# Feed-forward input projection rebuilt as a seven-product Winograd scheme, with new operand preparation, buffer tags and hidden-tile placement

A Trainium2 kernel in Tile, reviewed for correctness before it was run.

## The reference

~~~python
import math
import jax, jax.numpy as jnp
from jax import lax
import numpy as np
D_MODEL = 1024
BATCH = 1
SEQ = 512
DEPTH = 2
CHUNK = 64
QBLK = 128
POOL_WIDTH = D_MODEL
POOL_GROUPS = 4
POOL_GROUP = POOL_WIDTH // POOL_GROUPS
POOL_WINDOWS = (2, 4, 8, 16)
DIFF_QK_DIM = 128
DIFF_V_DIM = 2 * DIFF_QK_DIM
DIFF_HEADS = D_MODEL // DIFF_V_DIM
DIFF_QK_WIDTH = DIFF_HEADS * 2 * DIFF_QK_DIM
DIFF_V_WIDTH = DIFF_HEADS * DIFF_V_DIM
ROT_DIM = DIFF_QK_DIM // 4
ROPE_THETA = 500000.0
N_BRANCHES = 2
IN_WIDTH = POOL_WIDTH + 2 * DIFF_QK_WIDTH + DIFF_V_WIDTH + N_BRANCHES * D_MODEL
FFN_HIDDEN = -(-8 * D_MODEL // (3 * 256)) * 256
NORM_EPS = 1e-6
kernel_name = "hybrid_pool_diffattn_gated_block"
def rmsnorm(x, g):
    xf = x.astype(jnp.float32)
    y = xf * lax.rsqrt(jnp.mean(xf * xf, axis=-1, keepdims=True) + NORM_EPS)
    return (y * g.astype(jnp.float32)).astype(x.dtype)
def rotary_tables(seq, dtype):
    pos = jnp.arange(seq, dtype=jnp.float32)
    inv_freq = ROPE_THETA ** (-jnp.arange(0, ROT_DIM, 2, dtype=jnp.float32) / ROT_DIM)
    ang = pos[:, None] * inv_freq[None, :]
    return jnp.cos(ang).astype(dtype), jnp.sin(ang).astype(dtype)
def apply_partial_rotary(t, cos, sin):
    half = ROT_DIM // 2
    t1, t2, rest = t[..., :half], t[..., half:ROT_DIM], t[..., ROT_DIM:]
    return jnp.concatenate([t1 * cos - t2 * sin, t2 * cos + t1 * sin, rest], axis=-1)
def pool_mixer(u, w_pool, scale):
    b, s, _ = u.shape
    ug = u.reshape(b, s, POOL_GROUPS, POOL_GROUP)
    t_idx = jnp.arange(s, dtype=jnp.float32)[None, :, None]
    outs = []
    for gi, w in enumerate(POOL_WINDOWS):
        xg = ug[:, :, gi, :].astype(jnp.float32)
        c = jnp.cumsum(xg, axis=1)
        c_shift = jnp.pad(c, ((0, 0), (w, 0), (0, 0)))[:, :s]
        count = jnp.minimum(t_idx + 1.0, float(w))
        outs.append((c - c_shift) / count - xg)
    pooled = jnp.stack(outs, axis=2).astype(u.dtype)
    y = jnp.einsum('bsgc,gcd->bsgd', pooled, w_pool)
    return y.reshape(b, s, POOL_WIDTH) * scale
def diff_attention(q, k, v, lam):
    b, h, _, s, d = q.shape
    nblk = s // QBLK
    chunk_ids = jnp.arange(s) // CHUNK
    qb = q.reshape(b, h, 2, nblk, QBLK, d).transpose(3, 0, 1, 2, 4, 5)
    qc = chunk_ids.reshape(nblk, QBLK)
    scale = DIFF_QK_DIM ** -0.5
    neg = jnp.finfo(jnp.float32).min
    def one_block(args):
        qi, ci = args
        sc = jnp.einsum('bhcqd,bhckd->bhcqk', qi, k).astype(jnp.float32) * scale
        mask = ci[:, None] >= chunk_ids[None, :]
        p = jax.nn.softmax(jnp.where(mask, sc, neg), axis=-1)
        a = p[:, :, 0] - lam * p[:, :, 1]
        return jnp.einsum('bhqk,bhkv->bhqv', a.astype(v.dtype), v)
    out = lax.map(one_block, (qb, qc))
    return out.transpose(1, 2, 0, 3, 4).reshape(b, h, s, DIFF_V_DIM)
def setup_inputs(seed: int = 0) -> dict:
    key = jax.random.key(seed)
    ks = jax.random.split(key, 16)
    f32 = jnp.float32
    nrm = lambda k, shp, std: jax.random.normal(k, shp, f32) * std
    return {
        "x": jax.random.normal(ks[0], (BATCH, SEQ, D_MODEL), f32),
        "norm1_g": 1.0 + nrm(ks[1], (DEPTH, D_MODEL), 0.02),
        "w_in": nrm(ks[2], (DEPTH, D_MODEL, IN_WIDTH), D_MODEL ** -0.5),
        "q_norm_g": 1.0 + nrm(ks[3], (DEPTH, DIFF_QK_DIM), 0.02),
        "k_norm_g": 1.0 + nrm(ks[4], (DEPTH, DIFF_QK_DIM), 0.02),
        "lam_q1": nrm(ks[5], (DEPTH, DIFF_QK_DIM), 0.1),
        "lam_k1": nrm(ks[6], (DEPTH, DIFF_QK_DIM), 0.1),
        "lam_q2": nrm(ks[7], (DEPTH, DIFF_QK_DIM), 0.1),
        "lam_k2": nrm(ks[8], (DEPTH, DIFF_QK_DIM), 0.1),
        "subln_g": 1.0 + nrm(ks[9], (DEPTH, DIFF_V_DIM), 0.02),
        "pool_w": nrm(ks[10], (DEPTH, POOL_GROUPS, POOL_GROUP, POOL_GROUP), POOL_GROUP ** -0.5),
        "pool_scale": 1.0 + nrm(ks[11], (DEPTH, POOL_WIDTH), 0.02),
        "w_out": nrm(ks[12], (DEPTH, D_MODEL, D_MODEL), D_MODEL ** -0.5),
        "norm2_g": 1.0 + nrm(ks[13], (DEPTH, D_MODEL), 0.02),
        "w_ffn_in": nrm(ks[14], (DEPTH, D_MODEL, 2 * FFN_HIDDEN), D_MODEL ** -0.5),
        "w_ffn_out": nrm(ks[15], (DEPTH, FFN_HIDDEN, D_MODEL), FFN_HIDDEN ** -0.5),
    }
def reference(x, norm1_g, w_in, q_norm_g, k_norm_g, lam_q1, lam_k1, lam_q2, lam_k2,
              subln_g, pool_w, pool_scale, w_out, norm2_g, w_ffn_in, w_ffn_out):
    b, s, _ = x.shape
    cos, sin = rotary_tables(s, x.dtype)
    splits = np.cumsum([POOL_WIDTH, DIFF_QK_WIDTH, DIFF_QK_WIDTH, DIFF_V_WIDTH, D_MODEL]).tolist()
    for i in range(DEPTH):
        lam_init = 0.8 - 0.6 * math.exp(-0.3 * i)
        xn = rmsnorm(x, norm1_g[i])
        proj = xn @ w_in[i]
        u_pool, q, k, v, g_a, g_b = jnp.split(proj, splits, axis=-1)
        q = q.reshape(b, s, DIFF_HEADS, 2, DIFF_QK_DIM).transpose(0, 2, 3, 1, 4)
        k = k.reshape(b, s, DIFF_HEADS, 2, DIFF_QK_DIM).transpose(0, 2, 3, 1, 4)
        q = apply_partial_rotary(rmsnorm(q, q_norm_g[i]), cos, sin)
        k = apply_partial_rotary(rmsnorm(k, k_norm_g[i]), cos, sin)
        v = v.reshape(b, s, DIFF_HEADS, DIFF_V_DIM).transpose(0, 2, 1, 3)
        lam = (jnp.exp(jnp.sum(lam_q1[i].astype(jnp.float32) * lam_k1[i].astype(jnp.float32)))
               - jnp.exp(jnp.sum(lam_q2[i].astype(jnp.float32) * lam_k2[i].astype(jnp.float32)))
               + lam_init)
        o = diff_attention(q, k, v, lam)
        o = rmsnorm(o, subln_g[i]) * (1.0 - lam_init)
        attn_out = o.transpose(0, 2, 1, 3).reshape(b, s, DIFF_V_WIDTH)
        pool_out = pool_mixer(u_pool, pool_w[i], pool_scale[i])
        merged = jax.nn.sigmoid(g_a) * pool_out + jax.nn.sigmoid(g_b) * attn_out
        x = x + merged @ w_out[i]
        hn = rmsnorm(x, norm2_g[i])
        gate, up = jnp.split(hn @ w_ffn_in[i], 2, axis=-1)
        x = x + (jax.nn.silu(gate) * up) @ w_ffn_out[i]
    return x
_drawn_inputs = setup_inputs
def setup_inputs(seed=0):
    import zlib
    import numpy as np
    out = dict(_drawn_inputs(seed))
    spreads = {}
    factors = {'q_norm_g': 6.743,
     'k_norm_g': 6.864,
     'lam_k2': 4.866,
     'subln_g': 5.255,
     'pool_scale': 4.975,
     'norm2_g': 3.154}
    for name, (base, spread) in spreads.items():
        noise = np.random.default_rng([zlib.crc32(name.encode()), seed]).standard_normal(out[name].shape)
        drawn = base * np.exp(spread * noise) if base else spread * noise
        out[name] = __import__('jax').numpy.asarray(drawn.astype(out[name].dtype))
    for name, factor in factors.items():
        out[name] = (out[name] * factor).astype(out[name].dtype)
    return out
~~~

## The kernel before

This version passed the check below.

~~~python
import heapq
import math
from contextlib import ExitStack
import concourse.bass as bass
import concourse.tile as tile
from concourse import mybir
from concourse.masks import make_identity
from concourse._compat import with_exitstack
F32 = mybir.dt.float32
F32R = mybir.dt.float32r
AF = mybir.ActivationFunctionType
ALU = mybir.AluOpType
AX = mybir.AxisListType
PSUM = bass.MemoryType.PSUM
P = 128
D = 1024
S = 512
L = 2
NT = S // P
KD = D // P
QK = 128
VD = 256
CHUNK = 64
ROT = 32
HALF = ROT // 2
THETA = 500000.0
FF = 2816
EPS = 1e-6
WINDOWS = (2, 4, 8, 16)
MASKED = -3.0e38
ROUNDS = ((0, 8), (8, 16), (16, 22))
R_QG, R_LAM, R_SG = 0, 256, 768
ORDER = (3, 2, 1, 0)
HIDDEN_AT = {0: ("qk", 4), 4: ("v", 2), 6: ("u", 2), 8: ("m", 2), 10: ("qk", 4), 14: ("v", 2), 16: ("u", 2), 18: ("m", 2),
             20: ("qk", 4)}
QK_WAIT, SCORE_WAIT, PROB_WAIT, AV_WAIT, NORM_WAIT, MERGE_WAIT = 20400, 33600, 25200, 11400, 15000, 15000
def weight_plan():
    plan = []
    def block(name, layer, cols, k0=0, k1=KD):
        for k in range(k0, k1, 2):
            plan.append((name, layer, k, cols))
    def span(*parts):
        return [c for a, n in parts for c in range(a, a + n)]
    def qk(j):
        return span((1024 + 256 * j, 256), (2048 + 256 * j, 256))
    def vg(j):
        return span((3072 + 256 * j, 256), (5120 + 256 * j, 256))
    def ug(j):
        return span((256 * j, 256), (4096 + 256 * j, 256))
    for layer in range(L):
        def out(heads):
            for cb in range(2):
                for j in heads:
                    block("w_out", layer, span((512 * cb, 512)), 2 * j, 2 * j + 2)
        for i, j in enumerate(ORDER):
            block("w_in", layer, qk(j))
            if i >= 2:
                out(ORDER[i - 2:i - 1])
            block("w_in", layer, vg(j))
            if i:
                block("w_in", layer, ug(ORDER[i - 1]))
        block("w_in", layer, ug(ORDER[3]))
        out(ORDER[2:])
        def ffn_in(f):
            block("w_ffn_in", layer, span((P * f, 256), (FF + P * f, 256)))
        def ffn_out(f0, f1):
            for cb in range(2):
                block("w_ffn_out", layer, span((512 * cb, 512)), f0, f1)
        for r, (f0, f1) in enumerate(ROUNDS):
            for f in range(f0, f1, 2):
                ffn_in(f)
                if r and f == f0:
                    ffn_out(*ROUNDS[r - 1])
        ffn_out(*ROUNDS[-1])
    return plan
@with_exitstack
def trunk_kernel(
    ctx: ExitStack,
    tc: tile.TileContext,
    x: bass.AP,
    wts: bass.AP,
    pool_w: bass.AP,
    gains: bass.AP,
    rows: bass.AP,
    scales: bass.AP,
    tables: bass.AP,
    out: bass.AP,
):
    nc = tc.nc
    const = ctx.enter_context(tc.tile_pool(name="const", bufs=1))
    sb = ctx.enter_context(tc.tile_pool(name="sb", bufs=1))
    ps = ctx.enter_context(tc.tile_pool(name="ps", bufs=1, space=PSUM))
    def mm_ps():
        return ps.tile([P, 512], F32, name="mm", tag="mm", bufs=3)
    def s_ps():
        return ps.tile([P, 512], F32, name="sc", tag="sc", bufs=2)
    def tr_ps():
        return ps.tile([P, 512], F32, name="tr", tag="tr", bufs=2)
    oy = ps.tile([P, 2, VD], F32, name="oy", tag="oy")
    turns = [0]
    def o_ps():
        turns[0] += 1
        return oy[:, turns[0] % 2, :]
    res = [sb.tile([P, D], F32, name=f"res{t}", tag=f"res{t}") for t in range(NT)]
    ident = const.tile([P, P], F32, name="ident")
    mhalf = const.tile([P, 4], F32, name="mhalf")
    scale = const.tile([P, L * KD], F32, name="scale")
    tab = const.tile([P, 2 * NT * ROT + 4 * 16], F32, name="tab")
    cos_t = tab[:, :NT * ROT].rearrange("p (t r) -> p t r", t=NT)
    sin_t = tab[:, NT * ROT:2 * NT * ROT].rearrange("p (t r) -> p t r", t=NT)
    inv_t = tab[:, 2 * NT * ROT:].rearrange("p (j c) -> p j c", j=4)
    qkg = [const.tile([P, 2 * QK], F32, name=f"qkg{i}") for i in range(L)]
    sg = [const.tile([P, VD], F32, name=f"sg{i}") for i in range(L)]
    lams = [sb.tile([P, 2, 2, QK], F32, name="lv", tag="up", bufs=2) for i in range(L)]
    neglam = [const.tile([P, 1], F32, name=f"nl{i}") for i in range(L)]
    def spread(row):
        return row.partition_broadcast(P)
    def lambdas():
        for layer in range(L):
            lam_init = 0.8 - 0.6 * math.exp(-0.3 * layer)
            lv, nl = lams[layer], neglam[layer]
            lp = sb.tile([P, 2, QK], F32, name="lp", tag="qn", bufs=3)
            nc.vector.tensor_mul(lp, lv[:, :, 0, :], lv[:, :, 1, :])
            l2 = const.tile([P, 2], F32, name=f"l2{layer}")
            nc.vector.tensor_reduce(l2, lp, axis=AX.X, op=ALU.add)
            nc.scalar.activation(l2, l2, AF.Exp)
            nc.vector.tensor_sub(nl, l2[:, 1:2], l2[:, 0:1])
            nc.vector.tensor_scalar_add(nl, nl, -lam_init)
    plan = weight_plan()
    at = [0]
    def split(hi, lo, src):
        ins = nc.scalar.copy(hi, src)
        nc.vector.tensor_sub(lo, src, hi.bitcast(F32))
        return ins
    def split_half(hi, lo, src):
        nc.scalar.activation(hi, src, AF.Copy, scale=0.5)
        nc.vector.scalar_tensor_tensor(lo, src, 0.5, hi.bitcast(F32), op0=ALU.mult, op1=ALU.subtract)
    def piece(raw=None):
        i = at[0]
        at[0] += 1
        if raw is None:
            raw = sb.tile([P, 2, 512], F32, name="raw", tag="raw", bufs=3)
        nc.sync.dma_start(raw.rearrange("p a b -> p (a b)"), wts[i])
        hi = sb.tile([P, 2, 512], F32R, name="whi", tag="whi", bufs=8)
        lo = sb.tile([P, 2, 512], F32R, name="wlo", tag="wlo", bufs=8)
        split(hi, lo, raw)
        return [(hi[:, a, :], lo[:, a, :]) for a in range(2)]
    def wblock(n):
        return [pair for _ in range(n // 2) for pair in piece()]
    clock = [0]
    waiting = []
    count = [0]
    running = [False]
    def later(delay, what):
        heapq.heappush(waiting, (clock[0] + delay, count[0], what))
        count[0] += 1
    def run_due(done=None):
        if running[0]:
            return
        running[0] = True
        while waiting and (waiting[0][0] <= clock[0] if done is None else not done()):
            heapq.heappop(waiting)[2]()
        running[0] = False
        assert done is None or done()
    def product(acc, pairs):
        n = len(pairs)
        for i, ((ah, al), (bh, bl)) in enumerate(pairs):
            run_due()
            nc.tensor.matmul(acc, lhsT=ah, rhs=bh, start=i == 0, stop=False)
            nc.tensor.matmul(acc, lhsT=ah, rhs=bl, start=False, stop=False)
            nc.tensor.matmul(acc, lhsT=al, rhs=bh, start=False, stop=i == n - 1)
            clock[0] += 3 * acc.shape[-1]
    def transpose(dst, src):
        nc.tensor.transpose(dst, src, ident)
        clock[0] += 2 * P
    def rsqrt_mean(ss, n, width, times=(1.0,)):
        r = sb.tile([P, width], F32, name="r", tag="r", bufs=4)
        part = width // len(times)
        for i, f in enumerate(times):
            cs = slice(i * part, (i + 1) * part)
            nc.vector.tensor_scalar(r[:, cs], ss[:, cs], 1.0 / (n * f * f), EPS / (f * f), op0=ALU.mult, op1=ALU.add)
        nc.gpsimd.tensor_tensor(r, r, mhalf[:, :width], op=ALU.pow)
        return r
    def small(name, width=1):
        return sb.tile([P, width], F32, name=name, tag=name, bufs=4)
    ready = set()
    def need(*keys):
        run_due(lambda: all(k in ready for k in keys))
    def gain_row(i):
        g = sb.tile([P, D], F32, name="g", tag="tb")
        nc.sync.dma_start(g, spread(gains[i]))
        return [g[:, h * 512:(h + 1) * 512] for h in range(2)]
    def normed(key, t, xh, xl, g):
        xs = sb.tile([P, D], F32, name="xs", tag="mj", bufs=2)
        ss = small("ss")
        nc.scalar.activation(xs, res[t], AF.Square, accum_out=ss)
        r = rsqrt_mean(ss, D, 1)
        for half in range(2):
            cs = slice(half * 512, (half + 1) * 512)
            scaled = nc.vector.scalar_tensor_tensor(xs[:, cs], res[t][:, cs], r, g[half], op0=ALU.mult, op1=ALU.mult)
        def turn():
            for half in range(2):
                tp = tr_ps()
                for i in range(4):
                    k = half * 4 + i
                    transpose(tp[:, i * P:(i + 1) * P], xs[:, k * P:(k + 1) * P])
                tv = tp.rearrange("p (k c) -> p k c", k=4)
                ks = slice(half * 4, half * 4 + 4)
                copied = split(xh[:, ks, t * P:(t + 1) * P], xl[:, ks, t * P:(t + 1) * P], tv)
            ready.add((key, t))
            return copied
        if key == "x0" and not t:
            return scaled, turn
        later(NORM_WAIT, turn)
    def new_xT():
        xh = sb.tile([P, KD, S], F32R, name="xh", tag="xh")
        xl = sb.tile([P, KD, S], F32R, name="xl", tag="xl")
        return xh, xl
    def pair(name, tag, n):
        return [sb.tile([P, n, S], F32R, name=name + part, tag=tag, bufs=2) for part in "hl"]
    def rotate(qn, t):
        ca = cos_t[:, t, :].unsqueeze(1).broadcast_to([P, 4, ROT])
        m1 = sb.tile([P, 4, ROT], F32, name="m1", tag="m1", bufs=2)
        m2 = sb.tile([P, 4, ROT], F32, name="m2", tag="m2", bufs=2)
        nc.vector.tensor_mul(m1, qn[:, :, :ROT], ca)
        for a in range(2):
            sa = sin_t[:, t, a * HALF:(a + 1) * HALF].unsqueeze(1).broadcast_to([P, 4, HALF])
            b = (1 - a) * HALF
            nc.vector.tensor_mul(m2[:, :, a * HALF:(a + 1) * HALF], qn[:, :, b:b + HALF], sa)
        nc.vector.tensor_add(qn[:, :, :ROT], m1, m2)
    def token(t):
        return slice(t * P, (t + 1) * P)
    nc.scalar.dma_start(res[0], x[token(0), :])
    ones = const.tile([1, P], F32, name="ones")
    row = sb.tile([1, D], F32, name="row", tag="tb")
    nc.sync.dma_start(row, gains[0:1])
    make_identity(nc, ident)
    nc.gpsimd.memset(mhalf, -0.5)
    nc.vector.memset(ones, 1.0)
    g = [s_ps(), s_ps()]
    for h in range(2):
        nc.tensor.matmul(g[h], lhsT=ones, rhs=row[:, h * 512:(h + 1) * 512], start=True, stop=True)
    xh, xl = new_xT()
    scaled, turn0 = normed("x0", 0, xh, xl, g)
    raws = [sb.tile([P, 4, 512], F32, name="raw4", tag="qk", bufs=2) for _ in range(2)]
    raws = [raws[i // 2][:, i % 2 * 2:(i % 2 + 1) * 2, :] for i in range(4)]
    with tc.issue_after(scaled.ins):
        first = piece(raws[0])
    with tc.issue_after(turn0().ins):
        for i in range(1, 4):
            first += piece(raws[i])
            if i >= 2:
                nc.sync.dma_start(res[i - 1], x[token(i - 1), :])
                normed("x0", i - 1, xh, xl, g)
        nc.sync.dma_start(res[3], x[token(3), :])
        normed("x0", 3, xh, xl, g)
    nc.sync.dma_start(tab, tables)
    nc.sync.dma_start(scale, scales)
    for i in range(L):
        nc.sync.dma_start(qkg[i], spread(rows[i][R_QG:R_QG + 2 * QK]))
        nc.sync.dma_start(sg[i], spread(rows[i][R_SG:R_SG + VD]))
        nc.sync.dma_start(lams[i].rearrange("p a b c -> p (a b c)"), spread(rows[i][R_LAM:R_LAM + 4 * QK]))
    for layer in range(L):
        lam_init = 0.8 - 0.6 * math.exp(-0.3 * layer)
        def x_tok(t):
            return [(xh[:, k, token(t)], xl[:, k, token(t)]) for k in range(KD)]
        def x_all(t0=0, t1=NT):
            return [(xh[:, k, t0 * P:t1 * P], xl[:, k, t0 * P:t1 * P]) for k in range(KD)]
        def cut(pairs, c0, c1):
            return [(h[:, c0:c1], l[:, c0:c1]) for h, l in pairs]
        def attention(j, before, then):
            if before is not None:
                need(*((layer, before, "s", t) for t in range(NT)))
            qh, ql = pair("q", "qk", 4)
            mj = sb.tile([P, 2, S], F32, name="mj", tag="mj", bufs=2)
            def v_at(v, t):
                return v[:, t // 2, t % 2 * VD:(t % 2 + 1) * VD]
            def turn(t, qn):
                tp = tr_ps()
                for h in range(4):
                    transpose(tp[:, h * P:(h + 1) * P], qn[:, h, :])
                split(qh[:, :, token(t)], ql[:, :, token(t)], tp.rearrange("p (h c) -> p h c", h=4))
                later(SCORE_WAIT, lambda: scores(t))
            def scores(t):
                width = (t + 1) * P
                prob = []
                st = small("st", 2)
                mx = small("mx", 2)
                for c in range(2):
                    sc = s_ps()
                    product(sc[:, :width], [(
                        (qh[:, c, token(t)], ql[:, c, token(t)]), (qh[:, 2 + c, :width], ql[:, 2 + c, :width]))])
                    nc.vector.memset(sc[:CHUNK, width - CHUNK:width], MASKED)
                    nc.vector.tensor_reduce(mx[:, c:c + 1], sc[:, :width], axis=AX.X, op=ALU.max, negate=True)
                    pr = sb.tile([P, S], F32, name="pr", tag=f"pr{c}", bufs=2)
                    nc.scalar.activation(pr[:, :width], sc[:, :width], AF.Exp, bias=mx[:, c:c + 1], accum_out=st[:, c:c + 1])
                    prob.append(pr[:, :width])
                rc = small("rc", 2)
                nc.vector.reciprocal(rc, st)
                nc.vector.tensor_mul(rc[:, 1:2], rc[:, 1:2], neglam[layer])
                nc.vector.tensor_scalar_mul(prob[1], prob[1], rc[:, 1:2])
                nc.vector.scalar_tensor_tensor(prob[0], prob[0], rc[:, 0:1], prob[1], op0=ALU.mult, op1=ALU.add)
                later(PROB_WAIT, lambda: turn_prob(t, prob[0]))
                ready.add((layer, j, "s", t))
            def turn_prob(t, pr):
                tp = tr_ps()
                for k in range(t + 1):
                    transpose(tp[:, token(k)], pr[:, token(k)])
                ah = sb.tile([P, S], F32R, name="ah", tag="ah")
                al = sb.tile([P, S], F32R, name="al", tag="al")
                width = (t + 1) * P
                split(ah[:, :width], al[:, :width], tp[:, :width])
                later(AV_WAIT, lambda: weighted(t, ah, al))
            def weighted(t, ah, al):
                if (layer, j, "v", t) not in ready:
                    later(2400, lambda: weighted(t, ah, al))
                    return
                o = o_ps()
                product(o, [((ah[:, token(k)], al[:, token(k)]), (v_at(vh, k), v_at(vl, k))) for k in range(t + 1)])
                ss = small("sso")
                m = sb.tile([P, VD], F32, name="mt", tag="mt", bufs=3)
                nc.scalar.activation(m, o, AF.Square, accum_out=ss)
                r = rsqrt_mean(ss, VD, 1, (1.0 - lam_init,))
                nc.vector.scalar_tensor_tensor(m, o, r, sg[layer], op0=ALU.mult, op1=ALU.mult)
                nc.vector.scalar_tensor_tensor(m, tb[:, t, :], 1.0, m, op0=ALU.add, op1=ALU.mult)
                ready.add((layer, j, "o", t))
                later(MERGE_WAIT, lambda: turn_out(t, m))
            def turn_out(t, m):
                tp = tr_ps()
                for a in range(2):
                    transpose(tp[:, a * P:(a + 1) * P], m[:, a * P:(a + 1) * P])
                nc.scalar.copy(mj[:, :, token(t)], tp[:, :VD].rearrange("p (a c) -> p a c", a=2))
                ready.add((layer, j, "mj", t))
            w = wblock(KD) if layer or j != ORDER[0] else first
            for t in range(NT):
                need((f"x{layer}", t))
                acc = mm_ps()
                product(acc, list(zip(x_tok(t), w)))
                qn = sb.tile([P, 4, QK], F32, name="qn", tag="qn", bufs=3)
                ss = small("ss4", 4)
                for h in range(4):
                    nc.scalar.activation(qn[:, h, :], acc[:, h * QK:(h + 1) * QK], AF.Square, accum_out=ss[:, h:h + 1])
                r = rsqrt_mean(ss, QK, 4, (QK ** -0.5, 1.0))
                for h in range(4):
                    g = qkg[layer][:, h // 2 * QK:(h // 2 + 1) * QK]
                    nc.vector.scalar_tensor_tensor(
                        qn[:, h, :], acc[:, h * QK:(h + 1) * QK], r[:, h:h + 1], g, op0=ALU.mult, op1=ALU.mult)
                rotate(qn, t)
                later(QK_WAIT, lambda t=t, qn=qn: turn(t, qn))
                if not t and then is not None:
                    then()
            if before is not None:
                need(*((layer, before, "o", t) for t in range(NT)))
            vh, vl = pair("v", "v", 2)
            tb = sb.tile([P, NT, VD], F32, name="tb", tag="tb")
            w = wblock(KD)
            if not layer and j == ORDER[0]:
                lambdas()
            for t in range(NT):
                acc = mm_ps()
                product(acc, list(zip(x_tok(t), w)))
                split(v_at(vh, t), v_at(vl, t), acc[:, :VD])
                nc.scalar.activation(tb[:, t, :], acc[:, VD:], AF.Tanh, scale=0.5)
                ready.add((layer, j, "v", t))
            return mj
        def pool_weights(j):
            raw = sb.tile([P, 2, VD], F32, name="pwr", tag="raw", bufs=3)
            nc.scalar.dma_start(raw.rearrange("p a b -> p (a b)"), pool_w[layer, j])
            hi = sb.tile([P, 2, VD], F32R, name="pwh", tag="pwh")
            lo = sb.tile([P, 2, VD], F32R, name="pwl", tag="pwl")
            split(hi, lo, raw)
            return [(hi[:, a, :], lo[:, a, :]) for a in range(2)]
        def windowed(j, c, acc, uh, ul):
            window = WINDOWS[j]
            up = sb.tile([P, 16 + S], F32, name="up", tag="up", bufs=2)
            nc.vector.memset(up[:, :16], 0.0)
            nc.scalar.copy(up[:, 16:], acc)
            prev, step, n = up, 1, 0
            while step < window:
                cur = sb.tile([P, 16 + S], F32, name="us", tag=f"us{n % 2}")
                nc.vector.memset(cur[:, :16], 0.0)
                nc.vector.tensor_add(cur[:, 16:], prev[:, 16:], prev[:, 16 - step:16 + S - step])
                prev, step, n = cur, step * 2, n + 1
            head = sb.tile([P, 16], F32, name="head", tag="head", bufs=2)
            nc.vector.tensor_mul(head, prev[:, 16:32], inv_t[:, j, :])
            nc.vector.scalar_tensor_tensor(
                prev[:, 32:], prev[:, 32:], 1.0 / window, up[:, 32:], op0=ALU.mult, op1=ALU.subtract)
            nc.vector.tensor_sub(prev[:, 16:32], head, up[:, 16:32])
            split(uh[:, c, :], ul[:, c, :], prev[:, 16:])
        def merged(j, mj, mh, ml):
            w = wblock(KD)
            pw = pool_weights(j)
            uh, ul = pair("u", "u", 2)
            for c in range(2):
                acc = mm_ps()
                product(acc, list(zip(cut(w, c * P, (c + 1) * P), x_all())))
                windowed(j, c, acc, uh, ul)
            gates = []
            for c in range(2):
                acc = mm_ps()
                product(acc, list(zip(cut(w, VD + c * P, VD + (c + 1) * P), x_all())))
                ta = sb.tile([P, S], F32, name="ta", tag="ta", bufs=2)
                nc.scalar.activation(ta, acc, AF.Tanh, scale=0.5)
                gates.append(ta)
            need(*((layer, j, "mj", t) for t in range(NT)))
            for c in range(2):
                y = mm_ps()
                product(y, list(zip(cut(pw, c * P, (c + 1) * P), [(uh[:, a, :], ul[:, a, :]) for a in range(2)])))
                ta = gates[c]
                k = KD * layer + 2 * j + c
                nc.vector.scalar_tensor_tensor(ta, ta, 1.0, y, op0=ALU.add, op1=ALU.mult)
                nc.vector.scalar_tensor_tensor(ta, ta, scale[:, k:k + 1], mj[:, c, :], op0=ALU.mult, op1=ALU.add)
                split_half(mh[:, c, :], ml[:, c, :], ta)
        def add_out(pairs, t, cb, parts=1, store=False):
            n = 512 // parts
            for i in range(parts):
                here = mm_ps()[:, :n]
                product(here, [(a, (b[0][:, i * n:(i + 1) * n], b[1][:, i * n:(i + 1) * n])) for a, b in pairs])
                cs = slice(cb * 512 + i * n, cb * 512 + (i + 1) * n)
                nc.vector.tensor_add(res[t][:, cs], here, res[t][:, cs])
                if store:
                    nc.sync.dma_start(out[token(t), cs], res[t][:, cs])
        def project_out(heads, last):
            nonlocal xh, xl
            w = [wblock(2 * len(heads)) for cb in range(2)]
            if last:
                xh, xl = new_xT()
                g = gain_row(2 * layer + 1)
            for t in range(NT):
                for cb in range(2):
                    add_out([((ms[j][0][:, a, token(t)], ms[j][1][:, a, token(t)]), w[cb][2 * i + a])
                             for i, j in enumerate(heads) for a in range(2)], t, cb)
                if last:
                    normed(f"h{layer}", t, xh, xl, g)
        ms, mjs = {}, {}
        def mix(i):
            j = ORDER[i]
            if i == 2:
                need(*((layer, ORDER[3], "s", t) for t in range(NT)))
                ms[j] = pair("m", "qk", 4)
            else:
                ms[j] = pair("m", "m", 2)
            merged(j, mjs[j], *ms[j])
        for i, j in enumerate(ORDER):
            then = (lambda: project_out(ORDER[i - 2:i - 1], False)) if i >= 2 else None
            mjs[j] = attention(j, ORDER[i - 1] if i else None, then)
            if i:
                mix(i - 1)
        mix(3)
        project_out(ORDER[2:], True)
        hidden = {}
        def swiglu(f, gate, up):
            th = sb.tile([P, S], F32, name="th", tag=f"pr{f % 2}", bufs=2)
            nc.scalar.activation(th, gate, AF.Tanh, scale=0.5)
            nc.vector.scalar_tensor_tensor(th, th, 1.0, gate, op0=ALU.add, op1=ALU.mult)
            n = S // 2 if f == ROUNDS[-1][1] - 1 else S
            for c in range(0, S, n):
                cs = slice(c, c + n)
                nc.vector.scalar_tensor_tensor(th[:, cs], th[:, cs], 0.5, up[:, cs], op0=ALU.mult, op1=ALU.mult)
                split(hidden[f][0][:, cs], hidden[f][1][:, cs], th[:, cs])
        def ffn_in(f0):
            w = wblock(KD)
            if f0 in HIDDEN_AT:
                tag, n = HIDDEN_AT[f0]
                hh, hl = pair("f", tag, n)
                for i in range(n):
                    hidden[f0 + i] = (hh[:, i, :], hl[:, i, :])
            if f0 == 0:
                accs = [mm_ps(), mm_ps(), s_ps(), s_ps()]
                for h in range(2):
                    need(*((f"h{layer}", t) for t in range(2 * h, 2 * h + 2)))
                    for i in range(4):
                        c = (i % 2) * 2 + i // 2
                        product(accs[i][:, h * VD:(h + 1) * VD],
                                list(zip(cut(w, c * P, (c + 1) * P), x_all(2 * h, 2 * h + 2))))
                for i in range(2):
                    swiglu(i, accs[2 * i], accs[2 * i + 1])
                return
            for i in range(2):
                gate, up = mm_ps(), mm_ps()
                for acc, c in ((gate, i), (up, 2 + i)):
                    product(acc, list(zip(cut(w, c * P, (c + 1) * P), x_all())))
                swiglu(f0 + i, gate, up)
        def ffn_out(f0, f1, last):
            nonlocal xh, xl
            for cb in range(2):
                w = wblock(f1 - f0)
                if last and cb and layer + 1 < L:
                    xh, xl = new_xT()
                    g = gain_row(2 * layer + 2)
                for t in range(NT):
                    end = last and layer == L - 1
                    add_out([((hidden[f][0][:, token(t)], hidden[f][1][:, token(t)]), w[f - f0]) for f in range(f0, f1)],
                            t, cb, 2 if end and cb and t == NT - 1 else 1, end)
                    if last and cb and not end:
                        normed(f"x{layer + 1}", t, xh, xl, g)
        for r, (f0, f1) in enumerate(ROUNDS):
            for f in range(f0, f1, 2):
                ffn_in(f)
                if r and f == f0:
                    ffn_out(*ROUNDS[r - 1], False)
        ffn_out(*ROUNDS[-1], True)
    assert at[0] == len(plan) and not waiting
def constants():
    import numpy as np
    f = np.float32
    pos = np.arange(S, dtype=f)
    inv_freq = np.power(f(THETA), -np.arange(0, ROT, 2, dtype=f) / f(ROT)).astype(f)
    ang = pos[:, None] * inv_freq[None, :]
    cos, sin = np.cos(ang).astype(f), np.sin(ang).astype(f)
    def by_token(a):
        return a.reshape(NT, P, ROT).transpose(1, 0, 2).reshape(P, NT * ROT)
    a = by_token(np.concatenate([cos, cos], 1))
    b = by_token(np.concatenate([-sin, sin], 1))
    c = np.stack([f(1) / np.minimum(np.arange(16, dtype=f) + f(1), f(w)) for w in WINDOWS])
    c = np.broadcast_to(c.reshape(1, -1), (P, 64))
    return np.ascontiguousarray(np.concatenate([a, b, c], 1).astype(f))
def kernel(**inputs):
    import numpy as np
    import concourse.bacc as bacc
    from concourse.bass_utils import run_bass_kernel_spmd
    given = {k: np.asarray(v) for k, v in inputs.items()}
    plan = weight_plan()
    wts = np.empty((len(plan), P, 2, 512), np.float32)
    for i, (name, layer, k, cols) in enumerate(plan):
        part = given[name][layer][k * P:(k + 2) * P, cols]
        wts[i] = part.reshape(2, P, 512).transpose(1, 0, 2)
    pool_w = given["pool_w"].reshape(L, 4, 2, P, VD).transpose(0, 1, 3, 2, 4)
    gains = np.stack([given["norm1_g"], given["norm2_g"]], 1).reshape(L * 2, D)
    rows = np.concatenate(
        [given[n] for n in ("q_norm_g", "k_norm_g", "lam_q1", "lam_k1", "lam_q2", "lam_k2", "subln_g")], 1)
    arrays = {
        "in_x": given["x"].reshape(S, D),
        "in_wts": wts.reshape(len(plan), P, 1024),
        "in_pool_w": pool_w.reshape(L, 4, P, 2 * VD),
        "in_gains": gains,
        "in_rows": rows,
        "in_scales": given["pool_scale"].reshape(L * KD, P).T,
        "in_tables": constants(),
    }
    arrays = {k: np.ascontiguousarray(v) for k, v in arrays.items()}
    nc = bacc.Bacc("TRN2", target_bir_lowering=False, num_devices=1, dynamic_dma_scratch_size=1024)
    args = [nc.dram_tensor(k, v.shape, mybir.dt.from_np(v.dtype), kind="ExternalInput").ap() for k, v in arrays.items()]
    args.append(nc.dram_tensor("out_0", (S, D), F32, kind="ExternalOutput").ap())
    with tile.TileContext(nc) as tc:
        trunk_kernel(tc, *args)
    r = run_bass_kernel_spmd(nc, [arrays], core_ids=[0])
    return r.results[0]["out_0"].reshape(1, S, D)
~~~

## The change

The gate and up projections of the feed-forward layer are computed as a 2x2 block product with seven block multiplications instead of eight, which removes an eighth of the TensorE work there. Activations are laid out by `Quarters` into B blocks and their T combinations; `Ffn` forms the S combinations of the weights and combines the products through PSUM accumulation and VectorE adds. For unmodified weight blocks, an accumulating GpSimd DMA forms the low part, taking load off VectorE. The first two `Ffn` blocks are interleaved so that products on the first token half overlap the preparation of the second half.

~~~diff
--- before.py
+++ after.py
@@ -27,19 +27,19 @@
 FF = 2816
 EPS = 1e-6
 WINDOWS = (2, 4, 8, 16)
 MASKED = -3.0e38
+RAWS, SPLITS = 7, 6
 ROUNDS = ((0, 8), (8, 16), (16, 22))
 R_QG, R_LAM, R_SG = 0, 256, 768
 ORDER = (3, 2, 1, 0)
-HIDDEN_AT = {0: ("qk", 4), 4: ("v", 2), 6: ("u", 2), 8: ("m", 2), 10: ("qk", 4), 14: ("v", 2), 16: ("u", 2), 18: ("m", 2),
-             20: ("qk", 4)}
+HIDDEN_AT = {0: "u", 2: "m", 4: "pr", 6: "us", 8: "mj", 10: "u", 12: "m", 14: "pr", 16: "us", 18: "u", 20: "m"}
 QK_WAIT, SCORE_WAIT, PROB_WAIT, AV_WAIT, NORM_WAIT, MERGE_WAIT = 20400, 33600, 25200, 11400, 15000, 15000
 def weight_plan():
     plan = []
     def block(name, layer, cols, k0=0, k1=KD):
         for k in range(k0, k1, 2):
-            plan.append((name, layer, k, cols))
+            plan.append((name, layer, k, 2, cols))
     def span(*parts):
         return [c for a, n in parts for c in range(a, a + n)]
     def qk(j):
         return span((1024 + 256 * j, 256), (2048 + 256 * j, 256))
@@ -61,9 +61,11 @@
                 block("w_in", layer, ug(ORDER[i - 1]))
         block("w_in", layer, ug(ORDER[3]))
         out(ORDER[2:])
         def ffn_in(f):
-            block("w_ffn_in", layer, span((P * f, 256), (FF + P * f, 256)))
+            gate, up = span((P * f, 256)), span((FF + P * f, 256))
+            for k, cols in ((0, gate), (0, up), (4, up), (4, gate)):
+                plan.append(("w_ffn_in", layer, k, 4, cols))
         def ffn_out(f0, f1):
             for cb in range(2):
                 block("w_ffn_out", layer, span((512 * cb, 512)), f0, f1)
         for r, (f0, f1) in enumerate(ROUNDS):
@@ -138,14 +140,30 @@
     def piece(raw=None):
         i = at[0]
         at[0] += 1
         if raw is None:
-            raw = sb.tile([P, 2, 512], F32, name="raw", tag="raw", bufs=3)
+            raw = sb.tile([P, 2, 512], F32, name="raw", tag="raw", bufs=RAWS)
         nc.sync.dma_start(raw.rearrange("p a b -> p (a b)"), wts[i])
-        hi = sb.tile([P, 2, 512], F32R, name="whi", tag="whi", bufs=8)
-        lo = sb.tile([P, 2, 512], F32R, name="wlo", tag="wlo", bufs=8)
+        hi = sb.tile([P, 2, 512], F32R, name="whi", tag="whi", bufs=SPLITS)
+        lo = sb.tile([P, 2, 512], F32R, name="wlo", tag="wlo", bufs=SPLITS)
         split(hi, lo, raw)
         return [(hi[:, a, :], lo[:, a, :]) for a in range(2)]
+    def loaded():
+        i = at[0]
+        at[0] += 1
+        raw = sb.tile([P, 4, VD], F32, name="raw", tag="raw", bufs=RAWS)
+        nc.sync.dma_start(raw.rearrange("p a b -> p (a b)"), wts[i])
+        return i, raw
+    def parts(src, piece_no=None):
+        hi = sb.tile([P, 4, VD], F32R, name="whi", tag="whi", bufs=SPLITS)
+        lo = sb.tile([P, 4, VD], F32R, name="wlo", tag="wlo", bufs=SPLITS)
+        if piece_no is None:
+            split(hi, lo, src)
+        else:
+            nc.scalar.copy(hi, src)
+            nc.scalar.activation(lo, src, AF.Copy, scale=-1.0)
+            nc.gpsimd.dma_start(lo.rearrange("p a b -> p (a b)"), wts[piece_no], accum_op=ALU.add)
+        return hi, lo
     def wblock(n):
         return [pair for _ in range(n // 2) for pair in piece()]
     clock = [0]
     waiting = []
@@ -169,8 +187,19 @@
             nc.tensor.matmul(acc, lhsT=ah, rhs=bh, start=i == 0, stop=False)
             nc.tensor.matmul(acc, lhsT=ah, rhs=bl, start=False, stop=False)
             nc.tensor.matmul(acc, lhsT=al, rhs=bh, start=False, stop=i == n - 1)
             clock[0] += 3 * acc.shape[-1]
+    def pair_product(acc, a, b, start):
+        for i in range(2):
+            for k in range(4):
+                run_due()
+                ah, al = (x[:, k, i * P:(i + 1) * P] for x in a)
+                bh, bl = (x[:, k, :] for x in b)
+                nc.tensor.matmul(acc[:, i, :], lhsT=ah, rhs=bh, start=start and not i and not k, stop=False,
+                                 skip_group_check=True)
+                nc.tensor.matmul(acc[:, i, :], lhsT=ah, rhs=bl, start=False, stop=False, skip_group_check=True)
+                nc.tensor.matmul(acc[:, i, :], lhsT=al, rhs=bh, start=False, stop=i == 1 and k == 3, skip_group_check=True)
+                clock[0] += 3 * acc.shape[-1]
     def transpose(dst, src):
         nc.tensor.transpose(dst, src, ident)
         clock[0] += 2 * P
     def rsqrt_mean(ss, n, width, times=(1.0,)):
@@ -189,30 +218,70 @@
     def gain_row(i):
         g = sb.tile([P, D], F32, name="g", tag="tb")
         nc.sync.dma_start(g, spread(gains[i]))
         return [g[:, h * 512:(h + 1) * 512] for h in range(2)]
-    def normed(key, t, xh, xl, g):
+    def normed(key, t, xh, xl, g, into=None):
         xs = sb.tile([P, D], F32, name="xs", tag="mj", bufs=2)
         ss = small("ss")
         nc.scalar.activation(xs, res[t], AF.Square, accum_out=ss)
         r = rsqrt_mean(ss, D, 1)
         for half in range(2):
             cs = slice(half * 512, (half + 1) * 512)
             scaled = nc.vector.scalar_tensor_tensor(xs[:, cs], res[t][:, cs], r, g[half], op0=ALU.mult, op1=ALU.mult)
         def turn():
+            tvs = []
             for half in range(2):
                 tp = tr_ps()
                 for i in range(4):
                     k = half * 4 + i
                     transpose(tp[:, i * P:(i + 1) * P], xs[:, k * P:(k + 1) * P])
                 tv = tp.rearrange("p (k c) -> p k c", k=4)
-                ks = slice(half * 4, half * 4 + 4)
-                copied = split(xh[:, ks, t * P:(t + 1) * P], xl[:, ks, t * P:(t + 1) * P], tv)
+                tvs.append(tv)
+                if into is None:
+                    ks = slice(half * 4, half * 4 + 4)
+                    copied = split(xh[:, ks, t * P:(t + 1) * P], xl[:, ks, t * P:(t + 1) * P], tv)
+            if into is not None:
+                copied = into(t, tvs)
             ready.add((key, t))
             return copied
         if key == "x0" and not t:
             return scaled, turn
         later(NORM_WAIT, turn)
+    class Quarters:
+        def __init__(self):
+            four = [sb.tile([P, 4, 4, VD], F32R, name="xq" + p, tag="x" + p) for p in "hl"]
+            two = [sb.tile([P, 2, 4, VD], F32R, name="xr" + p, tag="qk", bufs=2) for p in "hl"]
+            one = [sb.tile([P, 4, VD], F32R, name="xt" + p, tag="v", bufs=2) for p in "hl"]
+            self.b11, self.b21, self.b22, self.t1 = ([x[:, i] for x in four] for i in range(4))
+            self.t2, self.t3 = ([x[:, i] for x in two] for i in range(2))
+            self.t4 = one
+            self.raw = {}
+        def put(self, t, tvs):
+            cs = slice(t % 2 * P, (t % 2 + 1) * P)
+            def out(to, src):
+                return split(to[0][:, :, cs], to[1][:, :, cs], src)
+            if t < 2:
+                for half, to in ((0, self.b11), (1, self.b21)):
+                    raw = sb.tile([P, 4, P], F32, name="xw", tag=f"pr{half}", bufs=2)
+                    nc.scalar.copy(raw, tvs[half])
+                    self.raw[t, half] = raw
+                    last = out(to, raw)
+                return last
+            r11, r21 = self.raw[t - 2, 0], self.raw[t - 2, 1]
+            def temp(tag, bufs):
+                return sb.tile([P, 4, P], F32, name="xd", tag=tag, bufs=bufs)
+            t1, t2, t3, t4 = temp("qn", 3), temp("qn", 3), temp("ta", 2), temp("ta", 2)
+            nc.vector.tensor_sub(t1, tvs[0], r11)
+            nc.vector.tensor_sub(t2, tvs[1], t1)
+            out(self.t2, t2)
+            out(self.t1, t1)
+            b22 = temp("qn", 3)
+            nc.scalar.copy(b22, tvs[1])
+            nc.vector.tensor_sub(t3, b22, tvs[0])
+            out(self.b22, b22)
+            out(self.t3, t3)
+            nc.vector.tensor_sub(t4, r21, t2)
+            return out(self.t4, t4)
     def new_xT():
         xh = sb.tile([P, KD, S], F32R, name="xh", tag="xh")
         xl = sb.tile([P, KD, S], F32R, name="xl", tag="xl")
         return xh, xl
@@ -376,9 +445,9 @@
             nc.vector.memset(up[:, :16], 0.0)
             nc.scalar.copy(up[:, 16:], acc)
             prev, step, n = up, 1, 0
             while step < window:
-                cur = sb.tile([P, 16 + S], F32, name="us", tag=f"us{n % 2}")
+                cur = sb.tile([P, 16 + S], F32, name="us", tag="us", bufs=2)
                 nc.vector.memset(cur[:, :16], 0.0)
                 nc.vector.tensor_add(cur[:, 16:], prev[:, 16:], prev[:, 16 - step:16 + S - step])
                 prev, step, n = cur, step * 2, n + 1
             head = sb.tile([P, 16], F32, name="head", tag="head", bufs=2)
@@ -419,20 +488,20 @@
                 cs = slice(cb * 512 + i * n, cb * 512 + (i + 1) * n)
                 nc.vector.tensor_add(res[t][:, cs], here, res[t][:, cs])
                 if store:
                     nc.sync.dma_start(out[token(t), cs], res[t][:, cs])
+        quarters = []
         def project_out(heads, last):
-            nonlocal xh, xl
             w = [wblock(2 * len(heads)) for cb in range(2)]
             if last:
-                xh, xl = new_xT()
+                quarters.append(Quarters())
                 g = gain_row(2 * layer + 1)
             for t in range(NT):
                 for cb in range(2):
                     add_out([((ms[j][0][:, a, token(t)], ms[j][1][:, a, token(t)]), w[cb][2 * i + a])
                              for i, j in enumerate(heads) for a in range(2)], t, cb)
                 if last:
-                    normed(f"h{layer}", t, xh, xl, g)
+                    normed(f"h{layer}", t, None, None, g, quarters[-1].put)
         ms, mjs = {}, {}
         def mix(i):
             j = ORDER[i]
             if i == 2:
@@ -448,40 +517,101 @@
                 mix(i - 1)
         mix(3)
         project_out(ORDER[2:], True)
         hidden = {}
-        def swiglu(f, gate, up):
-            th = sb.tile([P, S], F32, name="th", tag=f"pr{f % 2}", bufs=2)
+        def swiglu(to, h, gate, up):
+            th = sb.tile([P, 2, VD], F32, name="th", tag="tb", bufs=2)
             nc.scalar.activation(th, gate, AF.Tanh, scale=0.5)
             nc.vector.scalar_tensor_tensor(th, th, 1.0, gate, op0=ALU.add, op1=ALU.mult)
-            n = S // 2 if f == ROUNDS[-1][1] - 1 else S
-            for c in range(0, S, n):
-                cs = slice(c, c + n)
-                nc.vector.scalar_tensor_tensor(th[:, cs], th[:, cs], 0.5, up[:, cs], op0=ALU.mult, op1=ALU.mult)
-                split(hidden[f][0][:, cs], hidden[f][1][:, cs], th[:, cs])
+            nc.vector.scalar_tensor_tensor(th, th, 0.5, up, op0=ALU.mult, op1=ALU.mult)
+            cs = slice(h * VD, (h + 1) * VD)
+            for i in range(2):
+                split(to[i][0][:, cs], to[i][1][:, cs], th[:, i, :])
+        def hidden_pair(f0):
+            tag = HIDDEN_AT[f0]
+            if tag in ("u", "m", "mj"):
+                hh, hl = (sb.tile([P, 2, S], F32R, name="f" + part, tag=tag, bufs=2) for part in "hl")
+                return [(hh[:, i, :], hl[:, i, :]) for i in range(2)]
+            tags = (("pr0", 2), ("pr1", 2)) if tag == "pr" else (("up", 2), ("us", 2))
+            out = []
+            for tg, bufs in tags:
+                out.append([sb.tile([P, S], F32R, name="f" + part, tag=tg, bufs=bufs) for part in "hl"])
+            return out
+        class Ffn:
+            def __init__(self, f0):
+                q = quarters[-1]
+                n11, r11 = loaded()
+                _, r21 = loaded()
+                n22, r22 = loaded()
+                n12, r12 = loaded()
+                self.f0 = f0
+                s1 = sb.tile([P, 4, VD], F32, name="ws", tag="raw", bufs=RAWS)
+                a11 = parts(r11, n11)
+                nc.vector.tensor_add(s1, r21, r22)
+                nc.vector.tensor_sub(r21, r11, r21)
+                nc.vector.tensor_sub(r11, s1, r11)
+                s2 = parts(r11)
+                s1 = parts(s1)
+                a12 = parts(r12, n12)
+                nc.vector.tensor_sub(r12, r12, r11)
+                s3 = parts(r21)
+                s4 = parts(r12)
+                a22 = parts(r22, n22)
+                self.pairs = {1: (a11, q.b11), 2: (a12, q.b21), 3: (s4, q.b22), 4: (a22, q.t4), 5: (s1, q.t1), 6: (s2, q.t2),
+                              7: (s3, q.t3)}
+                self.to = hidden_pair(f0)
+                for i in range(2):
+                    hidden[f0 + i] = self.to[i]
+            def temp(self, tag, bufs=1):
+                return sb.tile([P, 2, VD], F32, name="c" + tag, tag=tag, bufs=bufs)
+            def p(self, n, acc, start=True):
+                pair_product(acc, *self.pairs[n], start)
+            def first(self):
+                self.a = s_ps().rearrange("p (i c) -> p i c", i=2)
+                self.p(1, self.a)
+                self.x1 = self.temp("qn", 3)
+                nc.scalar.copy(self.x1, self.a)
+            def second(self):
+                self.p(2, self.a, False)
+            def rest(self, second=False):
+                b, c = (mm_ps().rearrange("p (i c) -> p i c", i=2) for _ in range(2))
+                self.p(6, b)
+                x2 = self.temp("qn", 3)
+                nc.vector.tensor_add(x2, b, self.x1)
+                self.p(5, c)
+                p5 = self.temp("ah")
+                nc.scalar.copy(p5, c)
+                if second:
+                    self.second()
+                self.p(7, b, False)
+                x3 = self.temp("ta", 2)
+                nc.vector.tensor_add(x3, b, self.x1)
+                self.p(3, c, False)
+                c22 = self.temp("pwl")
+                nc.vector.tensor_add(c22, x3, p5)
+                c12 = self.temp("al")
+                nc.vector.tensor_add(c12, c, x2)
+                swiglu(self.to, 1, c12, c22)
+                d = tr_ps().rearrange("p (i c) -> p i c", i=2)
+                self.p(4, d)
+                c21 = self.temp("pwh")
+                nc.vector.tensor_add(c21, d, x3)
+                swiglu(self.to, 0, self.a, c21)
         def ffn_in(f0):
-            w = wblock(KD)
-            if f0 in HIDDEN_AT:
-                tag, n = HIDDEN_AT[f0]
-                hh, hl = pair("f", tag, n)
-                for i in range(n):
-                    hidden[f0 + i] = (hh[:, i, :], hl[:, i, :])
             if f0 == 0:
-                accs = [mm_ps(), mm_ps(), s_ps(), s_ps()]
-                for h in range(2):
-                    need(*((f"h{layer}", t) for t in range(2 * h, 2 * h + 2)))
-                    for i in range(4):
-                        c = (i % 2) * 2 + i // 2
-                        product(accs[i][:, h * VD:(h + 1) * VD],
-                                list(zip(cut(w, c * P, (c + 1) * P), x_all(2 * h, 2 * h + 2))))
-                for i in range(2):
-                    swiglu(i, accs[2 * i], accs[2 * i + 1])
-                return
-            for i in range(2):
-                gate, up = mm_ps(), mm_ps()
-                for acc, c in ((gate, i), (up, 2 + i)):
-                    product(acc, list(zip(cut(w, c * P, (c + 1) * P), x_all())))
-                swiglu(f0 + i, gate, up)
+                firsts = [Ffn(0), Ffn(2)]
+                need(*((f"h{layer}", t) for t in range(2)))
+                for x in firsts:
+                    x.first()
+                for x in firsts:
+                    x.second()
+                need(*((f"h{layer}", t) for t in range(2, 4)))
+                for x in firsts:
+                    x.rest()
+            elif f0 > 2:
+                x = Ffn(f0)
+                x.first()
+                x.rest(True)
         def ffn_out(f0, f1, last):
             nonlocal xh, xl
             for cb in range(2):
                 w = wblock(f1 - f0)
@@ -521,11 +651,11 @@
     from concourse.bass_utils import run_bass_kernel_spmd
     given = {k: np.asarray(v) for k, v in inputs.items()}
     plan = weight_plan()
     wts = np.empty((len(plan), P, 2, 512), np.float32)
-    for i, (name, layer, k, cols) in enumerate(plan):
-        part = given[name][layer][k * P:(k + 2) * P, cols]
-        wts[i] = part.reshape(2, P, 512).transpose(1, 0, 2)
+    for i, (name, layer, k, n, cols) in enumerate(plan):
+        part = given[name][layer][k * P:(k + n) * P, cols]
+        wts[i] = part.reshape(n, P, len(cols)).transpose(1, 0, 2).reshape(P, 2, 512)
     pool_w = given["pool_w"].reshape(L, 4, 2, P, VD).transpose(0, 1, 3, 2, 4)
     gains = np.stack([given["norm1_g"], given["norm2_g"]], 1).reshape(L * 2, D)
     rows = np.concatenate(
         [given[n] for n in ("q_norm_g", "k_norm_g", "lam_q1", "lam_k1", "lam_q2", "lam_k2", "subln_g")], 1)
~~~

## The check

The check is the build for the chip, then a run in the instruction-level simulator with its race detector on. The run must end, and the outputs must be finite and agree with the reference within bounds. The ways it can end:

A. it passes
B. a data race: two accesses to the same memory (SBUF, PSUM or DRAM) that nothing orders, a PSUM bank conflict among them
C. a semaphore race: a wait that different increments can meet, or an increment or clear that is not ordered with a wait and can change what the wait sees
D. deadlock or hang: instructions wait on each other for ever, whether the build finds the cycle, the simulator stops, or the run times out
E. NaN or inf turns up in an output or on the way
F. wrong values: finite, but they differ from the reference by more than the check allows
G. a read of memory that was never written or still holds another tile's data, or an access out of bounds
H. the build refuses the kernel: no space, an operand or instruction that the hardware rules do not allow, or a check of the builder such as low-precision accumulation
I. the chip stops the program with an error

## The review, before the run

**Algebra (safe).** The plan order `(0, gate), (0, up), (4, up), (4, gate)` matches r11, r21, r22, r12. S1 = r21+r22, S2 = S1-r11, S3 = r11-r21 and S4 = r12-S2. T1 = B12-B11, T2 = B22-T1, T3 = B22-B12 and T4 = B21-T2. The four outputs are P1+P2, x2+P5+P3, x3+P4 and x3+P5, which is Winograd's form with T4 negated. The host reshape to `(n, P, len(cols))` agrees with `raw` as `[P, 4, VD]`. The piece count still matches the plan.

**PSUM (safe).** Banks are 3 mm + 2 sc + 2 tr + 1 oy = 8. `pair_product` sets `start` only on the first matmul in the bank. That clears the bank's written-bits, so the second half overwrites and then accumulates. `self.p(2, self.a, False)` is ordered after the copy to `x1` by Tile. Each VectorE operation has at most one PSUM input.

**Low part by DMA (some doubt).** `lo` gets -hi from ScalarE, then `accum_op=ALU.add` from GpSimd. The Trainium skill's page "DMA: Bandwidth & Descriptors" allows both accumulate and cast only on that path, so the engine is right. Rounding of an fp32 source into an F32R destination is a small numeric risk.

**Slots of whi/wlo (safe if reordered).** There are six slots and seven pairs per `Ffn`. Steady consumption order P1, P6, P5, P2, P7, P3, P4 equals allocation order. For the first two blocks, a11 of `Ffn(2)` is the eighth tile. It needs P2 of `Ffn(0)` scheduled ahead of P1 of `Ffn(2)`, and that P2 is independent ready work. `raw` with seven slots also drains.

**Hidden tiles (safe).** u, m, pr and up/us serve round 0. mj holds 8-9, and the tags reused later follow the matching `ffn_out`.

**SBUF space and tag counts (doubtful).** Total use was about 228,064 bytes per partition against 229,376 - 1,024 = 228,352. 3+8+8 slots became 7+6+6, the same 19. But `th` asks for `tag="tb", bufs=2` while `tb`, `g` and `row` use the default 1. `pwr` still asks for `bufs=3` on `raw` against `RAWS` = 7. If a mismatch is refused, or the largest count wins, the build stops: a second 4,096-byte `tb` slot does not fit. If the first request wins, it fits.

**Slots of `qn` (least trust).** The tag has three slots. `first()` puts `self.x1 = self.temp("qn", 3)` there and holds it until `x3` in `rest()`. `put` for t >= 2 uses `qn` for t1, t2 and b22.

Code order follows from `clock`, relative to the start of the last `project_out`:
- Each t costs 2 x 4 x 1536 = 12,288, and each turn adds 2,048.
- `normed(2)` is queued at 38,912, so its turn is due at 53,912.
- `normed(3)` is queued at 53,248, so its turn is due at 68,248.
- P1 of `Ffn(0)` starts at 53,248. Turn 2 fires inside it, which is safe, and P1 ends at 61,440. x1 of `Ffn(0)` is then written.
- P1 of `Ffn(2)` ends at 67,584 and its x1 is written. Turn 3 has not fired.
- P2 of `Ffn(0)` reaches 68,352 at its second step, and turn 3 is emitted there.

Both x1 tiles now hold two `qn` slots. Turn 3's t1 takes the third. `nc.vector.tensor_sub(t2, tvs[1], t1)` needs a fourth while t1 is still its input. Neither x1 can be released before `rest()`, whose P6 needs `self.t2` including token block 3. That block comes from the blocked t2.

Reordering does not help, because tiles of a tag are first written in code order and both x1 tiles precede t1. Firing at `need(... range(2, 4))` would give the same cycle. Only firing before the second x1 would avoid it, and the turn is due 664 clock units after P1 of `Ffn(2)` ends.

**Other `qn` uses (safe).** In `rest()`, x1, x1 and x2 fit in three.

**Races and semaphores.** Tile orders all accesses, the accumulating DMA included.

Chances: A 0.12, B 0.01, C 0.01, D 0.52, E 0.01, F 0.04, G 0.02, H 0.26, I 0.01.

Forecast: D

## The result

The version was refused by the build.

~~~text
AssertionError: In a pool, same tags must have the same bufs, align_bytes and offset, but bufs 3 != 7 or align_bytes 32 != 32 or offset None != None for raw
  line 517, in trunk_kernel: mix(i - 1)
  line 512, in mix: merged(j, mjs[j], *ms[j])
  line 461, in merged: pw = pool_weights(j)
  line 436, in pool_weights: raw = sb.tile([P, 2, VD], F32, name="pwr", tag="raw", bufs=3)
~~~

## The repair

A later version passed the same check. Against the failing version:

~~~diff
--- before.py
+++ after.py
@@ -216,9 +216,10 @@
     def need(*keys):
         run_due(lambda: all(k in ready for k in keys))
     def gain_row(i):
-        g = sb.tile([P, D], F32, name="g", tag="tb")
-        nc.sync.dma_start(g, spread(gains[i]))
-        return [g[:, h * 512:(h + 1) * 512] for h in range(2)]
+        g = [sb.tile([P, 512], F32, name="g", tag="tb", bufs=2) for _ in range(2)]
+        for h in range(2):
+            nc.sync.dma_start(g[h], spread(gains[i][h * 512:(h + 1) * 512]))
+        return g
     def normed(key, t, xh, xl, g, into=None):
         xs = sb.tile([P, D], F32, name="xs", tag="mj", bufs=2)
         ss = small("ss")
@@ -301,7 +302,7 @@
         return slice(t * P, (t + 1) * P)
     nc.scalar.dma_start(res[0], x[token(0), :])
     ones = const.tile([1, P], F32, name="ones")
-    row = sb.tile([1, D], F32, name="row", tag="tb")
+    row = sb.tile([1, D], F32, name="row", tag="raw", bufs=RAWS)
     nc.sync.dma_start(row, gains[0:1])
     make_identity(nc, ident)
     nc.gpsimd.memset(mhalf, -0.5)
@@ -391,7 +392,7 @@
                 nc.scalar.activation(m, o, AF.Square, accum_out=ss)
                 r = rsqrt_mean(ss, VD, 1, (1.0 - lam_init,))
                 nc.vector.scalar_tensor_tensor(m, o, r, sg[layer], op0=ALU.mult, op1=ALU.mult)
-                nc.vector.scalar_tensor_tensor(m, tb[:, t, :], 1.0, m, op0=ALU.add, op1=ALU.mult)
+                nc.vector.scalar_tensor_tensor(m, tb[t // 2][:, t % 2, :], 1.0, m, op0=ALU.add, op1=ALU.mult)
                 ready.add((layer, j, "o", t))
                 later(MERGE_WAIT, lambda: turn_out(t, m))
             def turn_out(t, m):
@@ -421,7 +422,7 @@
             if before is not None:
                 need(*((layer, before, "o", t) for t in range(NT)))
             vh, vl = pair("v", "v", 2)
-            tb = sb.tile([P, NT, VD], F32, name="tb", tag="tb")
+            tb = [sb.tile([P, 2, VD], F32, name="tb", tag="tb", bufs=2) for _ in range(2)]
             w = wblock(KD)
             if not layer and j == ORDER[0]:
                 lambdas()
@@ -429,11 +430,11 @@
                 acc = mm_ps()
                 product(acc, list(zip(x_tok(t), w)))
                 split(v_at(vh, t), v_at(vl, t), acc[:, :VD])
-                nc.scalar.activation(tb[:, t, :], acc[:, VD:], AF.Tanh, scale=0.5)
+                nc.scalar.activation(tb[t // 2][:, t % 2, :], acc[:, VD:], AF.Tanh, scale=0.5)
                 ready.add((layer, j, "v", t))
             return mj
         def pool_weights(j):
-            raw = sb.tile([P, 2, VD], F32, name="pwr", tag="raw", bufs=3)
+            raw = sb.tile([P, 2, VD], F32, name="pwr", tag="raw", bufs=RAWS)
             nc.scalar.dma_start(raw.rearrange("p a b -> p (a b)"), pool_w[layer, j])
             hi = sb.tile([P, 2, VD], F32R, name="pwh", tag="pwh")
             lo = sb.tile([P, 2, VD], F32R, name="pwl", tag="pwl")
@@ -546,12 +547,13 @@
                 self.f0 = f0
                 s1 = sb.tile([P, 4, VD], F32, name="ws", tag="raw", bufs=RAWS)
                 a11 = parts(r11, n11)
+                a12 = None if f0 else parts(r12, n12)
                 nc.vector.tensor_add(s1, r21, r22)
                 nc.vector.tensor_sub(r21, r11, r21)
                 nc.vector.tensor_sub(r11, s1, r11)
                 s2 = parts(r11)
                 s1 = parts(s1)
-                a12 = parts(r12, n12)
+                a12 = a12 or parts(r12, n12)
                 nc.vector.tensor_sub(r12, r12, r11)
                 s3 = parts(r21)
                 s4 = parts(r12)
@@ -597,20 +599,16 @@
                 nc.vector.tensor_add(c21, d, x3)
                 swiglu(self.to, 0, self.a, c21)
         def ffn_in(f0):
-            if f0 == 0:
-                firsts = [Ffn(0), Ffn(2)]
-                need(*((f"h{layer}", t) for t in range(2)))
-                for x in firsts:
-                    x.first()
-                for x in firsts:
-                    x.second()
-                need(*((f"h{layer}", t) for t in range(2, 4)))
-                for x in firsts:
-                    x.rest()
-            elif f0 > 2:
-                x = Ffn(f0)
+            x = Ffn(f0)
+            if f0:
                 x.first()
                 x.rest(True)
+            else:
+                need(*((f"h{layer}", t) for t in range(2)))
+                x.first()
+                x.second()
+                need(*((f"h{layer}", t) for t in range(2, 4)))
+                x.rest()
         def ffn_out(f0, f1, last):
             nonlocal xh, xl
             for cb in range(2):
~~~

## Which parts matter

Each of these was run through the same check:

- only the part of the repair at lines 304 to 394 (from `row = sb.tile([1, D], F32, name="row", tag="tb")`) of the failing version: was refused by the build ("IndexError: too many indices for AP: access pattern is 2-dimensional, but 3 were indexed /   line 186, in product: run_due() /   line 180, in run_due: heapq.heappop(waiting)[2]()")
- only the part of the repair at lines 432 to 436 (from `nc.scalar.activation(tb[:, t, :], acc[:, VD:], AF.Tanh, scale=0.5)`) of the failing version: was refused by the build ("IndexError: too many indices for AP: access pattern is 2-dimensional, but 3 were indexed /   line 676, in kernel: trunk_kernel(tc, *args) /   line 515, in trunk_kernel: mjs[j] = attention(j, ORDER[i - 1] if i else None, then)")
- the repair without its part at lines 424 to 424 (from `tb = sb.tile([P, NT, VD], F32, name="tb", tag="tb")`) of the failing version: was refused by the build ("IndexError: too many indices for AP: access pattern is 2-dimensional, but 3 were indexed /   line 674, in kernel: trunk_kernel(tc, *args) /   line 516, in trunk_kernel: mjs[j] = attention(j, ORDER[i - 1] if i else None, then)")
- the repair without its part at lines 554 to 614 (from `a12 = parts(r12, n12)`) of the failing version: deadlocked ("DeadlockException: Deadlock detected! / Tile raw_4211 (needed by I-4212, InstDMACopy from kernel.py::154) is waiting for a slot of tag 'raw' (without tag= or offset=, a tile's tag is its name) of pool 'sb' (bufs=7); all of that tag's slots are held by raw_3697, raw_3699, raw_3701, raw_3703, raw_4207, raw_4209, ws_3705. / Tile whi_3718 (needed by I-3720, InstTensorCopy from kernel.py::134) is waiting for a slot of tag 'whi' (without tag= or offset=, a tile's tag is its name) of pool 'sb' (bufs=6); all of that tag's slots are held by whi_3668, whi_3672, wh")
- only the part of the repair at lines 219 to 221 (from `g = sb.tile([P, D], F32, name="g", tag="tb")`) of the failing version: was refused by the build, as before
- only the part of the repair at lines 424 to 424 (from `tb = sb.tile([P, NT, VD], F32, name="tb", tag="tb")`) of the failing version: was refused by the build, as before

## Why

**The fault.** The change sets `RAWS, SPLITS = 7, 6` and asks for tag `raw` with `bufs=RAWS` in `piece`, `loaded` and `Ffn.__init__`. `pool_weights` keeps the old count: `raw = sb.tile([P, 2, VD], F32, name="pwr", tag="raw", bufs=3)`. A pool accepts only one count per tag.

**Order of events.** In layer 0, `attention(ORDER[0])` takes its first weights from `first`, whose raw tiles have tag `qk`. Its second `w = wblock(KD)` reaches `piece()` with no buffer given, which is the first use of `raw` and records 7. `attention(ORDER[1])` follows. Then `mix(i - 1)` with i = 1 calls `merged`, which makes the first call of `pool_weights`. The `tile()` call there asks for 3, and the assertion reports `bufs 3 != 7`. This happens while the kernel is traced, before anything is scheduled.

**What removes it.** By reading, `bufs=RAWS` in `pool_weights` removes this refusal. It is a cure: `pwr` needs 2,048 bytes of a 4,096-byte slot and simply becomes one more user of the seven slots.

No run tests that line alone. The part at 432 to 436 holds it, but that run stopped earlier on the half-changed `tb` indexing. The repair without 554 to 614 got past the assertion and then deadlocked, so the other parts together suffice to clear the refusal.

**A second mismatch, by reading.** `th` asks for `tag="tb", bufs=2`, while `row`, `g` and `tb` take the pool's default of 1. The same rule would refuse it later, in `swiglu`; this was not run alone. The repair halves `g` and `tb` into two 2,048-byte tiles with `bufs=2`. It moves `row` to `raw`, so `tb` still needs 4,096 bytes in all. The edits at 394, 424 and 432 go together: three runs with only some of them end in `IndexError`, and the run with 424 alone was also refused, with no message shown.

**What has nothing to do with the refusal.** The `a12` lines and the new `ffn_in`, reverted together in one run, cure another fault that the refusal hid. Without them the build deadlocks on `raw` and `whi`.

If tiles and instructions share one counter, the numbers can be counted through `Ffn.__init__`. `raw_3697` is its first tile, `ws_3705` is `s1`, and `whi_3718` with I-3720 is the high part made by `s1 = parts(s1)`. The preceding block starts 46 numbers earlier (44 plus two hidden tiles). This makes `whi_3668` and `whi_3672` its S2 and S1 parts. The earlier block is therefore `Ffn(0)`, the holder, and the later block is `Ffn(2)`, the waiter. `raw_4211`, the third load of `Ffn(4)`, comes later still and waits for `Ffn(2)`'s raw tiles.

`Ffn(0)` releases S2 and S1 only in `rest()`, which the code places after both `second()` calls. `Ffn(2).second()` needs its `a12`, written after `whi_3718`.

**Not settled.** The message is cut off. It does not show whether TensorE order alone closes that cycle, or whether the `qn` slots held by the two `x1` tiles also block P6. The repair builds one `Ffn` at a time, which removes both possibilities.

## On a chip

Only the builder objects: the assertion stops the kernel while it is traced, so no program exists that could do harm on a chip. This rests on the tool message and its traceback; no skill page speaks of it.

## The review in hindsight

The review named the cause but chose another letter. It wrote "`pwr` still asks for `bufs=3` on `raw` against `RAWS` = 7" and then left three rules open: refused, largest wins, or "If the first request wins, it fits". The code pointed to the first. In the version that passed, every explicit count of a tag agrees at all its uses. The change itself rewrote `windowed` to `tag="us", bufs=2` to match `hidden_pair`.

It also did not weigh which failure comes first. A check inside a `tile()` call fires while the code is traced. A deadlock over slots appears only when the traced work is scheduled, so even a sound deadlock argument ranks behind a refusal.

Its sense that the interleaved first two blocks deadlock was right as a second fault: the repair without lines 554 to 614 deadlocked. However, the printed waiters are `raw` and `whi`, which it closed with "`raw` with seven slots also drains" and "safe if reordered". The `qn` cycle it worked out is neither shown nor refuted by the cut message.

## What to carry to other kernels

When a change alters a tag's `bufs`, list every `tile()` call with that tag, those left on the pool's default included: one differing count stopped this build. Rank faults by when they are found, since a refusal during tracing hides a deadlock behind it. After clearing the refusal, count the slots again: here seven `whi` tiles per block against six slots, with two blocks interleaved, still deadlocked, with `whi` among the waiters.
